# A change to a kernel

A Trainium2 kernel in raw Bass. Each change is traced through the code before it is run; then its result is given, and at the end why.

## The inputs

From the reference program:

~~~python
D_MODEL = 2048
BATCH = 1
SEQ = 256
DEPTH = 1
N_MIXERS = 3
EPS = 1e-6
GLA_HEADS = 4
GLA_DK = D_MODEL // 2
GLA_DV = D_MODEL
GLA_HK = GLA_DK // GLA_HEADS
GLA_HV = GLA_DV // GLA_HEADS
GLA_RANK = 16
GLA_TAU = 16.0
GLA_CHUNK = 64
GLA_IN = 2 * GLA_DK + 2 * GLA_DV + GLA_RANK
POOL_WINDOWS = (2, 4, 8, 16)
POOL_GROUPS = 4
POOL_GW = D_MODEL // POOL_GROUPS
DIFF_HEADS = 8
DIFF_HD = D_MODEL // DIFF_HEADS // 2
DIFF_VD = 2 * DIFF_HD
Q_BLOCK = 128
REL_BUCKETS = 32
REL_MAX_DIST = 128
FFN_HIDDEN = ((8 * D_MODEL + 3 * 256 - 1) // (3 * 256)) * 256
N_GLA = (DEPTH + 2) // N_MIXERS
N_POOL = (DEPTH + 1) // N_MIXERS
N_DIFF = DEPTH // N_MIXERS
D_HEAD = 128
NSA_HEADS = 8
NSA_KV_GROUPS = 2
NSA_Q_PER_KV = NSA_HEADS // NSA_KV_GROUPS
SB_HEADS = 8
MIX_WIDTH = (NSA_HEADS + SB_HEADS) * D_HEAD
NSA_KV_WIDTH = NSA_KV_GROUPS * D_HEAD
IN_WIDTHS = (NSA_HEADS * D_HEAD,) + (NSA_KV_WIDTH,) * 6 + (NSA_HEADS * 3,) + (SB_HEADS * D_HEAD,) * 3
IN_COLS = sum(IN_WIDTHS)
def setup_inputs(seed=0):
    out = dict(first_inputs(seed))
    for name, value in second_inputs(seed + 1).items():
        if name != "x":
            out[name + "_2"] = value
    return out
def setup_inputs(seed=0):
    import zlib
    import numpy as np
    out = dict(_drawn_inputs(seed))
    spreads = {}
    factors = {'gla_b_a': 3.096,
     'gla_g_norm': 5.999,
     't5_table_2': 3.016,
     'norm_mix_2': 5.576,
     'cmp_pos_k_2': 8.0,
     'cmp_pos_v_2': 8.0,
     'norm_mem_q_2': 8.0,
     'norm_mem_kv_2': 8.0,
     'norm_ffn_2': 58.432,
     'norm_final_2': 7.708}
    for name, (base, spread) in spreads.items():
        noise = np.random.default_rng([zlib.crc32(name.encode()), seed]).standard_normal(out[name].shape)
        drawn = base * np.exp(spread * noise) if base else spread * noise
        out[name] = __import__('jax').numpy.asarray(drawn.astype(out[name].dtype))
    for name, factor in factors.items():
        out[name] = (out[name] * factor).astype(out[name].dtype)
    return out
~~~

## The kernel

This version passes the check below. Parts that the changes do not touch are left out, as marked.

~~~python
import math
from contextlib import ExitStack
import numpy as np
import concourse.bass as bass
from concourse import mybir
P = 128
D = 2048
KD = D // P
TOK = 256
TT = TOK // P
GLA_H, GLA_DK, GLA_DV, GLA_RANK = 4, D // 2, D, 16
FFN = ((8 * D + 3 * 256 - 1) // (3 * 256)) * 256
NSA_H, NSA_G, SB_H, DH = 8, 2, 8, 128
NSA_R = NSA_H // NSA_G
CMP_LEN, CMP_STRIDE = 32, 16
N_CMP = (TOK - CMP_LEN) // CMP_STRIDE + 1
BUCKETS, MAX_DIST = 32, 128
MEM_H, N_MEM = 4, 256
PEER_H, PEER_K, PEER_KEYS = 8, 16, 128
PEER_E = PEER_H * PEER_K
# ... lines 21 to 27 left out
CH = 512
TILE = 2048
RING = 4
UNIT = TILE // 2
# ... lines 32 to 37 stand in the diff
DIAGS = 4
N_DENSE = 32
LEAD = 9
BATCH = 16
# ... lines 42 to 96 left out
T_SB = T_CMP + 4
T_OUT2 = T_SB + 24
T_MEM = T_OUT2 + 16
T_MEMO = T_MEM + 12
T_PQ = T_MEMO + 4
N_TILES = T_PQ + 16
TURN_BANKS = {"n0": (6,), "n1": (6, 7), "n2": (6,), "n3": (6, 7), "c00": (6,), "c01": (7,), "n4": (6,), "c10": (7,),
# ... lines 104 to 146 left out
    for tt in range(TT):
# ... lines 148 to 162 left out
def top16(ch, V, rows):
# ... lines 164 to 166 left out
    for s, s2, v, i in rows:
# ... lines 168 to 170 left out
    for s, s2, v, i in rows:
        ch.post(V.max(v[:, 8:16], s2))
    ch.join()
    for s, s2, v, i in rows:
        ch.post(V.max_index(i[:, 8:16], v[:, 8:16], s2))
    ch.join()
def hybrid_block(nc, stream, par, consts, xT, memT, subk, gfin_row, u_tab, v_tab, bias_scratch, bias_rows, out):
# ... lines 178 to 181 left out
    with ExitStack() as ctx:
# ... lines 183 to 185 left out
        def sem(name):
            if name not in sems:
                sems[name] = ctx.enter_context(nc.semaphore(name))
            return sems[name]
        f32r = mybir.dt.float32r
# ... lines 191 to 203 stand in the diff
        GWL, _ = place("GWL", [P, KD, 24], f32r, at + 4 * 128)
        AGL, at = place("AGL", [P, KD, GLA_RANK], f32r, at)
        at += 4 * 256
        ST, at = place("ST", [P, 96], at=at)
        CO, at = place("CO", [P, N_KEPT], at=at)
        PA, at = place("PA", [P, W_KEPT], at=at)
# ... lines 210 to 215 stand in the diff
        def split_views(name, at, tiles):
            h, b = place(name + "_h", [P, tiles, TOK], f32r, ARENA_AT + 4 * at)
            l, b = place(name + "_l", [P, tiles, TOK], f32r, b)
            return h, l, (b - ARENA_AT) // 4
# ... lines 220 to 234 left out
        RS = XR
# ... lines 236 to 242 left out
        TMP, _ = take(a - 8 * P, 8, P)
        QP, KP = QPK[:, 0:8, :], QPK[:, 8:16, :]
        XT = QPK
        YS = QPK.rearrange("p a b -> p (a b)").rearrange("p (t d) -> p t d", d=D)
        YH, YL, _ = split_views("Y", 0, KD)
# ... lines 248 to 251 left out
        GWT, _ = take(a, KD, 24)
        XH1, a = take(a, TT, D)
        AH, AL, _ = split_views("A", a - KD * TOK, 8)
# ... lines 255 to 267 left out
        BLK, _ = take(a, 2, CMP_LEN, 2 * N_CMP)
        HID, _ = take(a, TOK, parts=2 * N_CMP)
        SBF, b = take(a, 2, 2, 384)
        NH, NL, _ = split_views("N", 0, NSA_H)
        L, a = take(a, 2, 4, TOK)
        XH2, _ = take(a, TT, D)
        PT, a = take(a, 2, 1536)
        PTC1, a = take(a, NSA_R, TOK, parts=N_CMP)
        PTC0, _ = take(NSA_H * TOK, NSA_R, TOK, parts=N_CMP)
# ... lines 277 to 280 left out
        GE, _ = place("GE", [P, 4, 4 * N_CMP], at=SMALL_AT)
# ... lines 282 to 286 left out
        XH3, _ = take(a, TT, D)
# ... lines 288 to 291 left out
        MSQ, _ = take(c, 4, CH)
# ... lines 293 to 296 left out
        DGM, _ = place("DGM", [P, TT, P], at=SMALL_AT + 1024)
        PQ, a = take(0, KD, TOK)
        SK, a = take(a, 16, P)
        HN, a = take(a, TT, D)
        XH4, _ = take(a, TT, D)
# ... lines 302 to 304 left out
        JUNK, a = take(a, D)
# ... lines 306 to 308 left out
        DIAG = rstd[:, 2:4, :].rearrange("p a (b c) -> p (a b) c", c=P)
# ... lines 310 to 315 left out
        GA, a = take(a, TT, PEER_E)
# ... lines 317 to 323 left out
        XN = XR
# ... lines 325 to 335 left out
        DENSE_H = [take(0, N_DENSE, P)[0], take(10 * 1024, N_DENSE, P)[0]]
        ONE_HOT = [take(12288, RING_OF[0], P)[0], take(6144, RING_OF[1], P)[0]]
        IA_GATE, _ = take(KD * TOK, 2, BATCH, N_DENSE)
# ... lines 339 to 341 left out
        used = sem("weight_units_multiplied")
# ... lines 343 to 349 left out
        RSTD = {name: ST[:, 40 + 2 * n:42 + 2 * n] for n, name in enumerate(("norm0", "norm1", "norm2", "memn", "norm3", "norm4"))}
# ... lines 351 to 359 left out
        def turn_count(name, j):
            return 8 * TURNED.index(name) + j + 1
# ... lines 362 to 371 left out
        class Chain:
            def __init__(self, eng, name):
                self.eng, self.sem, self.n, self.off = eng, sem(name), 0, 0
            def post(self, ins):
                self.n += 1
                ins.then_inc(self.sem, 1)
# ... lines 378 to 391 left out
        def split_hi(act, u, i=0):
# ... lines 393 to 398 left out
            if u >= UNITS:
# ... lines 400 to 402 left out
                act.wait_ge(used, i * 16 + (last + 1))
                act.wait_ge(sem("gains_in"), 16)
            gain = gain_of(u)
            if gain is None:
                nc.scalar.activation(half_tile(WH, u), raw_half(u), ACT.Copy).then_inc(hi_done, 1)
                return
            nc.scalar.activation(half_tile(WH, u)[:, 0:CH], raw_half(u)[:, 0:CH], ACT.Copy, scale=gain[0])
            nc.scalar.activation(half_tile(WH, u)[:, CH:UNIT], raw_half(u)[:, CH:UNIT], ACT.Copy, scale=gain[1]).then_inc(hi_done, 1)
        def split_lo(dve, u, i=0):
# ... lines 412 to 421 left out
            for d in range(2):
                s = slice(d * CH, (d + 1) * CH)
                ins = nc.vector.scalar_tensor_tensor(out=half_tile(WL, u)[:, s], in0=raw_half(u)[:, s], scalar=gain[d],
                                                     in1=half_tile(WH, u).bitcast(f32)[:, s], op0=ALU.mult, op1=ALU.subtract)
            ins.then_inc(split, 1)
# ... lines 427 to 448 left out
        IN2_AT = [T_IN2 + 4 * n for n in range(5)] + [T_SB + 4 * n for n in range(6)]
        block = ctx.enter_context(nc.Block())
        @block.sync
        def _(sp):
# ... lines 453 to 469 left out
            for s in range(RING):
                sp.wait_ge(used, 2 * (T_CMP + s + 1))
# ... lines 472 to 483 left out
            for n, tile in enumerate(MEM_ORDER):
                sp.wait_ge(split, 2 * (T_MEM + n + 1 - RING))
                sp.dma_start(ring[:, n % RING, :], stream[T_MEM + tile]).then_inc(full[n % RING], 16)
# ... lines 487 to 491 left out
            sp.dma_start(GROW, bass.AP(gfin_row.tensor, 0, [[0, P], [1, D]])).then_inc(sem("gfin_in"), 16)
# ... lines 493 to 499 left out
        def _(pe):
            mm = nc.tensor.matmul
            def three(o, pairs, start, stop):
                for n, (l, r) in enumerate(pairs):
                    last = mm(o, l, r, start=start and n == 0, stop=stop and n == 2)
                return last
            def chunk(c, t, rhs, form, tiles=4, i=0, i_pair=0, ready=None, part=None):
                xh, xl = rhs
                lo, hi = part or (0, tiles)
                if lo == 0:
                    pe.wait_ge(pair_free[c % 2], c // 2 + 1 + i_pair)
                for u in range(int(2 * (t + lo)), int(2 * (t + hi))):
                    if ready and u % 2 == 0:
                        name, count = ready
                        pe.wait_ge(sem(name), count + (u // 2 - t))
                    pe.wait_ge(split, i * 16 + (u + 1))
                    wh, wl = (half_tile(w, u).rearrange("p (k n) -> p k n", k=2) for w in (WH, WL))
                    for k in range(2):
                        kt = 2 * (u - 2 * t) + k
                        first, end = kt == 0, kt == 4 * tiles - 1
                        if form == "T":
                            o = pair_sub(c)
                            for s in range(4):
                                h, l = wh[:, k, s * P:(s + 1) * P], wl[:, k, s * P:(s + 1) * P]
                                last = three(o[:, s, :], ((h, xh[:, kt, :]), (h, xl[:, kt, :]), (l, xh[:, kt, :])),
                                             start=first and s % 2 == 0, stop=end and s % 2 == 1)
                        else:
                            for s in range(TT):
                                last = block_n(c, u, k, kt, s, rhs, first, end)
                    last.then_inc(used, 1)
            def block_n(c, u, k, kt, s, rhs, start, stop):
                xh, xl = rhs
                wh, wl = (half_tile(w, u)[:, k * CH:(k + 1) * CH] for w in (WH, WL))
                h, l = xh[:, kt, s * P:(s + 1) * P], xl[:, kt, s * P:(s + 1) * P]
                return three(pair(c)[:, s, :], ((h, wh), (h, wl), (l, wh)), start=start, stop=stop)
            def turn(name, j, bank, after=None):
                tt, q = j // 4, j % 4
                pe.wait_ge(sem("xhat_act" if q < 2 else "xhat_dve"), tile_count(name, tt))
                if after is not None:
                    pe.wait_ge(sem("norm_split"), turn_count(name, after))
                for k in range(4):
# ... lines 541 to 546 stand in the diff
                mm(ps[:, 7, :], E[:, 0, 0:P], E[:, 0, 0:CH], start=True, stop=True)
            chunk(0, T_GLA_IN, XX, "T", ready=("raw_split", 1))
            pe.wait_ge(sem("consts_in"), 16)
            for j in range(8):
                tt, q = j // 4, j % 4
                if j == 4:
                    chunk(1, T_GLA_IN + 4, XX, "T", part=(0, 1))
# ... lines 554 to 558 left out
            chunk(1, T_GLA_IN + 4, XX, "T", part=(1, 4))
# ... lines 560 to 562 left out
            mm(ps[0:NSA_H, 7, :], PA[0:BUCKETS, W_TAB:W_TAB + NSA_H], GC[0:BUCKETS, C_OH - N_KEPT:C_OH - N_KEPT + 512],
               start=True, stop=True).then_inc(sem("bias_mm"), 1)
            pe.wait_ge(sem("stat_diagonals"), 2)
            for tt in range(TT):
                last = mm(ps[:, 6, tt * P:(tt + 1) * P], ones, DG0[:, tt, :], start=True, stop=True)
            last.then_inc(sem("stat_rows"), 1)
            chunk(2, T_GLA_IN + 8, XX, "T")
            chunk(3, T_GLA_IN + 12, XX, "T")
# ... lines 571 to 655 left out
            chunk(c + 1, T_GLA_OUT + 4, (YH, YL), "N", part=(0, 2))
            for j in range(4, 8):
                turn_x(j)
            chunk(c + 1, T_GLA_OUT + 4, (YH, YL), "N", part=(2, 4))
# ... lines 660 to 665 left out
            def turn_raw(name, q):
                pe.wait_ge(sem("residual_added"), RAW_ADDED[name] + q + 1)
                for tt in range(TT):
                    j = 2 * q + tt
                    if j >= 4:
                        pe.wait_ge(sem("norm_split"), turn_count(name, j - 4))
                    for k in range(4):
                        last = nc.tensor.transpose(ps[:, 4 + j % 4, k * P:(k + 1) * P], XR[:, tt, (4 * q + k) * P:(4 * q + k + 1) * P], ident)
                    last.then_inc(sem("turned"), 1)
            def chunk_raw(name, c, t, form, turns):
                for q in range(4):
# ... lines 677 to 683 stand in the diff
            turn_raw("norm1", 1)
            chunk(c + 3, T_GLA_OUT + 12, (YH, YL), "N", part=(0, 2))
            turn_raw("norm1", 2)
            chunk(c + 3, T_GLA_OUT + 12, (YH, YL), "N", part=(2, 4))
# ... lines 688 to 697 left out
            def gu_chunk(n, i=0):
                chunk(c + n, T_GU + 4 * n, XX, "N", i=i, i_pair=i, part=(0, 1))
                turn_act(n - 1, i)
                chunk(c + n, T_GU + 4 * n, XX, "N", i=i, i_pair=i, part=(1, 4))
            chunk_raw("norm1", c, T_GU, "N", {2: 3})
# ... lines 703 to 712 left out
            def down(j, i=0, first=False):
                if j % 4 == 0:
                    pe.wait_ge(sem("ffn_act_split"), i * 2 + (j // 4 + 1))
                for u in range(2 * (T_DOWN + j), 2 * (T_DOWN + j) + 2):
# ... lines 717 to 720 left out
                    last.then_inc(used, 1)
# ... lines 722 to 732 left out
            for d in range(2):
# ... lines 734 to 737 left out
                last.then_inc(used, 1)
# ... lines 739 to 755 left out
            pe.sem_inc(used, 4)
            banks = [0, 1, 2, 3, 4, 5, 6, 7]
            pe.wait_ge(sem("down_added"), 4)
            turn_first("norm2", banks)
# ... lines 760 to 771 stand in the diff
            def blocks(kv):
                for j in range(4):
                    u = 2 * T_CMP + 4 * kv + j
                    pe.wait_ge(full[u // 2 % RING], 16 * (u // 2 // RING + 1))
                    for l in range(8):
                        last = mm(ps[0:2 * N_CMP, 7, kv * P:(kv + 1) * P], BLK[:, kv, 8 * j + l, :], raw_half(u)[:, l * P:(l + 1) * P],
                                  start=j + l == 0, stop=j == 3 and l == 7)
                    last.then_inc(used, 1)
# ... lines 780 to 791 left out
            def cmp_out():
                pe.wait_ge(sem("cmp_gelu"), 1)
                mm(ps[:, 7, 0:2 * N_CMP], PA[:, W_W2:W_W2 + P], GE[:, 0, 0:2 * N_CMP], start=True, stop=True)
# ... lines 795 to 807 left out
            def cmp_transposes(g, tt):
                pe.wait_ge(sem("cmp_p"), tt + 1)
                bank = TURN_BANKS[f"c{g}{tt}"][0]
# ... lines 811 to 867 left out
            def sb_after(n):
# ... lines 869 to 873 left out
                for j in range(2):
                    o = ps[:, 6 + j, :]
                    f = SBF[:, n % 2, j, :]
                    mm(o[:, 0:TOK], after_mask, f[:, 0:TOK], start=True, stop=False)
                    mm(o[:, P:TOK], ones, f[:, TOK:TOK + P], start=False, stop=False)
                    last = mm(o[:, TOK:TOK + P], after_mask, f[:, TOK:TOK + P], start=False, stop=True)
                last.then_inc(sem("sb_after"), 1)
            def sb_o(n):
# ... lines 882 to 885 left out
                for j in range(2):
                    h = 2 * n + j
                    o, w = ps[:, 4 + n % 2, j * TOK:(j + 1) * TOK], SBZ[:, n % 2, j, :]
                    mm(o, VS[:, 0, h * P:(h + 1) * P], w[:, 0:TOK], start=True, stop=False)
                    last = mm(o[:, P:TOK], VS[:, 1, h * P:(h + 1) * P], w[:, TOK:TOK + P], start=False, stop=True)
# ... lines 891 to 897 stand in the diff
                    cmp_turn()
                if i < 4:
                    nsa_logits(i)
# ... lines 901 to 953 left out
            for j in range(8):
                tt, q = j // 4, j % 4
                if j == 4:
                    chunk(c + 1, T_OUT2 + 4, XX, "N", part=(3, 4))
# ... lines 958 to 962 left out
            def out2_chunk(n):
                chunk(c + n, T_OUT2 + 4 * n, NX, "N", part=(0, 2))
                chunk(c + n, T_OUT2 + 4 * n, XX, "N", part=(2, 4))
# ... lines 966 to 968 left out
            for tt in range(TT):
                last = mm(ps[:, 4, tt * P:(tt + 1) * P], ones, DGM[:, tt, :], start=True, stop=True)
            last.then_inc(sem("stat_rows"), 1)
            chunk(c + 3, T_OUT2 + 12, NX, "N", part=(0, 2))
            chunk(c + 3, T_OUT2 + 12, XX, "N", part=(2, 4))
            c = chunk_of["mem"]
            chunk(c, T_MEM, (MNH, MNL), "T", part=(0, 2), ready=("raw_split", 9))
            pe.wait_ge(sem("stat_rows_read"), 2)
            turn_raw("norm3", 0)
            turn_raw("norm3", 1)
            chunk(c, T_MEM, (MNH, MNL), "T", part=(2, 4), ready=("raw_split", 9))
# ... lines 980 to 986 stand in the diff
            for tt in range(TT):
                for h in range(MEM_H):
                    last = mm(ps[:, 4 + 2 * tt + h // 2, (h % 2) * N_MEM:(h % 2 + 1) * N_MEM],
                              MQ[:, h, tt * P:(tt + 1) * P], MK[:, h, :], start=True, stop=True)
                last.then_inc(sem("mem_logits"), 1)
            chunk(c + 1, T_MEM + 8, (MNH, MNL), "N", part=(2.5, 3.5))
            pe.wait_ge(pair_free[c % 2], (c + 2) // 2 + 2)
            for tt in range(TT):
                if tt:
                    chunk(c + 1, T_MEM + 8, (MNH, MNL), "N", part=(3.5, 4))
# ... lines 997 to 1004 left out
            for h in range(MEM_H):
                o = ps[:, 6 + h // 2, (h % 2) * TOK:(h % 2 + 1) * TOK]
                for st in range(2):
                    last = mm(o, MV[:, st, h * P:(h + 1) * P], MPT[:, st, h, :], start=st == 0, stop=st == 1)
# ... lines 1009 to 1012 left out
            chunk(c, T_MEMO, (MOH, MOL), "N", tiles=1, part=(0, 0.5))
            pe.wait_ge(sem("attention_read"), 8)
            chunk(c, T_MEMO, (MOH, MOL), "N", tiles=1, part=(0.5, 1))
            for n in range(1, 3):
                chunk(c + n, T_MEMO + n, (MOH, MOL), "N", tiles=1)
            turn_raw("norm4", 0)
            chunk(c + 3, T_MEMO + 3, (MOH, MOL), "N", tiles=1)
            turn_raw("norm4", 1)
            c = chunk_of["pq"]
            def scores(tt, j0, j1):
                for j in range(j0, j1):
                    last = mm(ps[:, 4 + j // 4, (j % 4) * P:(j % 4 + 1) * P], PQ[:, j, tt * P:(tt + 1) * P], SK[:, j, :],
                              start=True, stop=True)
                last.then_inc(sem("peer_scores"), 1)
            for n in range(4):
# ... lines 1028 to 1034 stand in the diff
                    pe.wait_ge(sem("pq_ready"), n)
                    scores(0, 4 * n - 4, 4 * n)
            pe.wait_ge(sem("pq_ready"), 4)
            scores(0, 12, 16)
# ... lines 1039 to 1048 left out
            def dense_gates(tt, b):
# ... lines 1050 to 1054 left out
                for k in range(BATCH):
                    last = mm(ps[:, (4, 0)[tt] + b % 2, k * N_DENSE:(k + 1) * N_DENSE], ONE_HOT[tt][:, (BATCH * b + k) % RING_OF[tt], :],
                              IA_GATE[:, n % 2, k, :], start=True, stop=True)
                last.then_inc(sem("dense_h"), 1)
            def dense_rows(n, c):
                pe.wait_ge(sem(f"row_in{n % ROWS}"), 16 * (n // ROWS + 1))
# ... lines 1061 to 1067 stand in the diff
                pe.wait_ge(sem(f"row_in{n % ROWS}"), 16 * (n // ROWS + 1))
                pe.wait_ge(sem("diagonals"), k + 1)
                tt = g // PEER_H
# ... lines 1071 to 1077 stand in the diff
            k = 0
            for n, (tab, g, j) in enumerate(ROW_ORDER):
                if n in TURN_AT:
                    turn_ids(TURN_AT[n])
                if n in BATCH_AT:
                    dense_gates(*BATCH_AT[n])
                if tab == "dense":
                    dense_rows(n, g)
                elif tab == "v" and (ROW_DONE[n][0] == "pe" or n >= FIRST_SHARED):
# ... lines 1087 to 1089 left out
        def _(pool):
            ch = Chain(pool, "pool_chain")
            nc.gpsimd.memset(E[:, 0, 0:CH], 0.0).then_inc(sem("cleared_then_first_sum"), 1)
# ... lines 1093 to 1104 left out
            for n in range(1, 9):
# ... lines 1106 to 1108 left out
                if n == 1:
                    ins = nc.gpsimd.tensor_tensor(KP[:, :, 0:P], QK[:, 8:16, 0:P],
                                                  E[:, 1, :].rearrange("p (a b) -> p a b", b=P), ALU.mult)
                else:
# ... lines 1113 to 1115 left out
                    ins = nc.gpsimd.tensor_tensor(kp, kk, E[:, 1, :].rearrange("p (a m) -> p a m", m=m), ALU.mult)
                ch.mark(ins, "level_factors_ready_k")
            pool.wait_ge(sem("params_in"), 16)
            pool.wait_ge(sem("bias_repeated"), 16)
            pool.dma_start(bass.AP(bias_scratch.tensor, 0, [[KD, P], [1, KD]]), PA[:, W_GFFN:W_GFFN + KD]).then_inc(sem("bias_stored"), 16)
# ... lines 1121 to 1128 left out
            pool.wait_ge(sem("bias_stored"), 32)
            pool.dma_start(GFFN, bass.AP(bias_scratch.tensor, 0, [[0, P], [1, D]])).then_inc(sem("peer_tables_in"), 16)
            last_row = pool.to_reg(PEER_KEYS * PEER_KEYS - 1)
            for n, (tab, g, j) in enumerate(ROW_ORDER):
                if n < 4:
                    pool.wait_ge(split, 2 * (N_TILES - 3 + n))
                elif n == 4:
                    pool.wait_ge(used, 2 * (N_TILES - 2))
                elif n == 6:
                    pool.wait_ge(used, 2 * (N_TILES - 1))
                elif n == 8:
                    pool.wait_ge(used, 2 * N_TILES)
                elif n >= ROWS:
# ... lines 1142 to 1154 stand in the diff
        def _(act):
            ch = Chain(act, "act_chain")
            A = nc.scalar.activation
            W = Splitter(act, split_hi)
# ... lines 1159 to 1161 left out
            def square_part(name, tt, n):
                A(XHAT[name][:, tt, n * CH:(n + 1) * CH], XR[:, tt, n * CH:(n + 1) * CH], ACT.Square,
                  accum_out=SQS[:, tt, n:n + 1]).then_inc(sem("squares"), 1)
            def xhat(name, tt):
                wait_norm(act, "rstd", f"{name}.{tt}")
                A(XHAT[name][:, tt, 0:D // 2], XR[:, tt, 0:D // 2], ACT.Copy, scale=RSTD[name][:, tt:tt + 1]).then_inc(sem("xhat_act"), 1)
# ... lines 1168 to 1174 stand in the diff
            for g in range(4):
                act.wait_ge(sem(f"x_in{g}"), 16)
                A(HH[:, 4 * g:4 * g + 4, :], XT[:, 4 * g:4 * g + 4, :], ACT.Copy).then_inc(sem("raw_leading"), 1)
                if g < 2:
                    W.unit()
                    W.unit()
            for n in range(4):
                W.until(4 * n + 4)
                act.wait_ge(used, 8 * n + 8)
                ch.link(A(QK[:, 4 * n:4 * n + 4, :], pair_sub(n), ACT.Copy))
                act.sem_inc(pair_free[n % 2], 1)
                act.sem_inc(sem("qk_raw"), 1)
                if n == 0:
# ... lines 1188 to 1193 left out
                    for tt in range(TT):
                        A(DG0[:, tt, :], ident, ACT.Copy, scale=RSTD["norm0"][:, tt:tt + 1]).then_inc(sem("stat_diagonals"), 1)
# ... lines 1196 to 1202 left out
            def gla_chunk(n):
                c = 4 + n
                act.wait_ge(used, 8 * c + 8)
                for tt in range(TT):
                    if n < 4:
                        A(VN[:, tt, n * CH:(n + 1) * CH], pair(c)[:, tt, :], ACT.Copy, scale=RSTD["norm0"][:, tt:tt + 1]).then_inc(sem("v_ready"), 1)
                    else:
                        A(RS[:, tt, (n - 4) * CH:(n - 3) * CH], pair(c)[:, tt, :], ACT.Tanh, scale=HS0[:, tt:tt + 1]).then_inc(sem("r_tanh"), 1)
# ... lines 1211 to 1220 left out
            def leading_y(h):
                act.wait_ge(sem("y_turned"), h + 1)
                at = (4, 4, 4, 6)[h]
                A(YH[:, 4 * h:4 * h + 4, :], ps[:, at:at + 2, :].rearrange("p b (s t) -> p (b s) t", t=TOK), ACT.Copy).then_inc(sem("raw_leading"), 1)
# ... lines 1225 to 1252 left out
            for j in range(0, 8, 2):
# ... lines 1254 to 1256 left out
                A(XR[:, j // 4, CH * (j % 4):CH * (j % 4 + 1)], ps[:, 4 + j % 4, :], ACT.Copy).then_inc(sem("x_kept_act"), 1)
# ... lines 1258 to 1260 left out
                for tt in range(TT):
                    square_part(name, tt, n)
            def raw_leading(name, q):
# ... lines 1264 to 1270 stand in the diff
            W.until(T_GLA_OUT + 8)
            raw_squares("norm1", 0)
            raw_squares("norm1", 1)
            W.until(T_GLA_OUT + 10)
            raw_leading("norm1", 0)
            W.until(T_GLA_OUT + 12)
            raw_leading("norm1", 1)
            raw_squares("norm1", 2)
            W.until(T_GLA_OUT + 14)
            raw_leading("norm1", 2)
            W.until(T_GLA_OUT + 16)
            raw_squares("norm1", 3)
            raw_roots("norm1")
            W.until(T_GU + 2)
            raw_leading("norm1", 3)
            c0 = chunk_of["gu"]
            act.sem_inc(sem("ffn_act_kept"), 2)
            def keep_act(n, i=0):
# ... lines 1289 to 1291 left out
                A(AC[:, k:k + 2, :] if isinstance(k, int) else AC[:, bass.ds(k, 2), :],
                  ps[:, 4 + n % 2, :].rearrange("p (s t) -> p s t", t=TOK), ACT.Copy).then_inc(sem("ffn_act_kept"), 1)
            def gu_chunk(n, i=0, first=0):
# ... lines 1295 to 1298 left out
                act.wait_ge(used, i * 16 + 2 * (T_GU + 4 * n + 4))
                act.wait_ge(sem("gu_half"), i * 2 + (n + 1))
                act.wait_ge(sem("params_in"), 16)
                for tt in range(TT):
                    ins = A(TH[:, n % 2, tt, :], pair(c0 + n)[:, tt, 0:CH // 2], ACT.Tanh, scale=HALF_R[:, tt:tt + 1])
                ins.then_inc(c_tanh, 1)
            wait_norm(act, "rstd", "norm1.1")
# ... lines 1306 to 1341 left out
            def in2_copy(n, form):
                W.until(IN2_AT[n] + 4)
                act.wait_ge(used, 2 * (IN2_AT[n] + 4))
# ... lines 1345 to 1350 left out
            A(GTT, ps[0:24, 4, 0:TOK], ACT.Copy).then_inc(sem("gates_kept"), 1)
            act.wait_ge(sem("gates_then_hidden_turned"), 1)
            A(GT, ps[:, 4, TOK:TOK + 128].rearrange("p (a b) -> p a b", b=64)[:, :, 0:24], ACT.Tanh, scale=0.5).then_inc(sem("gates_tanh"), 1)
# ... lines 1354 to 1364 left out
            def cmp_pt(g, tt):
                act.wait_ge(sem("transposes"), turns_until(f"c{g}{tt}"))
                bank = TURN_BANKS[f"c{g}{tt}"][0]
# ... lines 1368 to 1389 left out
            def nsa_o(g):
                act.wait_ge(sem("attention_o"), g + 1)
                A(NH[:, 4 * g:4 * g + 4, :], ps[:, 6:8, :].rearrange("p b (s t) -> p (b s) t", t=TOK), ACT.Copy).then_inc(sem("attention_leading"), 1)
# ... lines 1393 to 1407 left out
            def sb_o(n):
                act.wait_ge(sem("attention_o"), 2 + n + 1)
                A(HH[:, 8 + 2 * n:10 + 2 * n, :], ps[:, 4 + n % 2, :].rearrange("p (s t) -> p s t", t=TOK), ACT.Copy).then_inc(sem("attention_leading"), 1)
# ... lines 1411 to 1481 left out
            for g in range(4):
                A(MNH[:, 4 * g:4 * g + 4, :], ML[:, 4 * g:4 * g + 4, :], ACT.Copy).then_inc(sem("raw_leading"), 1)
# ... lines 1484 to 1486 left out
            for tt in range(TT):
                A(DGM[:, tt, :], ident, ACT.Copy, scale=RSTD["memn"][:, tt:tt + 1]).then_inc(sem("stat_diagonals"), 1)
# ... lines 1489 to 1502 left out
            act.wait_ge(used, 2 * (T_MEM + 10))
# ... lines 1504 to 1517 left out
            for tt in range(TT):
                if tt:
                    act.wait_ge(used, 2 * (T_MEM + 12))
                    for st in range(TT):
                        A(MV[:, st, :], pair(c + 1)[:, st, :], ACT.Copy, scale=RSTD["memn"][:, st:st + 1]).then_inc(sem("mem_v_ready"), 1)
# ... lines 1523 to 1530 left out
            for n in range(2):
                act.wait_ge(sem("attention_o"), 7 + n)
                A(MOH[:, 2 * n:2 * n + 2, :], ps[:, 6 + n, :].rearrange("p (s t) -> p s t", t=TOK), ACT.Copy).then_inc(sem("attention_leading"), 1)
# ... lines 1534 to 1550 left out
            def keep_scores(tt, n):
                act.wait_ge(sem("peer_scores"), 4 * tt + n + 1)
                A(SS[tt][:, 4 * n:4 * n + 4, :], ps[:, 4 + n, :].rearrange("p (b k) -> p b k", k=P), ACT.Copy,
                  scale=RSTD["norm4"][:, tt:tt + 1]).then_inc(sem("scores_kept"), 1)
            for n in range(4):
                W.until(T_PQ + 4 * n + 4)
                act.wait_ge(used, 2 * (T_PQ + 4 * n + 4))
# ... lines 1558 to 1568 left out
            def diagonal(g, j, k):
                act.wait_ge(sem("hidden"), g + 1)
                if k >= DIAGS:
                    act.wait_ge(sem("rows_pe"), DIAG_READ[k - DIAGS])
                at = 16 * (g % PEER_H) + j
                A(DIAG[:, k % DIAGS, :], ident, ACT.Copy, scale=GA[:, g // PEER_H, at:at + 1]).then_inc(sem("diagonals"), 1)
# ... lines 1575 to 1586 left out
            def keep_dense_h(tt, b):
                act.wait_ge(sem("dense_h"), BATCHES * tt + b + 1)
                A(DENSE_H[tt][:, :, b * BATCH:(b + 1) * BATCH],
                  ps[:, (4, 0)[tt] + b % 2, 0:BATCH * N_DENSE].rearrange("p (t a) -> p a t", a=N_DENSE), ACT.Copy).then_inc(sem("dense_h_kept"), 1)
# ... lines 1591 to 1616 left out
        def _(dve):
# ... lines 1618 to 1620 left out
            def rest(whole, lead, low, counter):
                V.tensor_tensor(low, whole, lead.bitcast(f32), ALU.subtract).then_inc(sem(counter), 1)
            def mean(name, cols, parts, squares):
# ... lines 1624 to 1626 left out
                ch.mark(V.tensor_scalar(cols, cols, 1.0 / D, EPS, ALU.mult, ALU.add), "means_ready")
# ... lines 1628 to 1630 left out
            def norm_tile(name, tt):
                r = RSTD[name][:, tt:tt + 1]
                mean(f"{name}.{tt}", r, SQS[:, tt, :], ("squares", 8 + 8 * TURNED.index(name) + SQUARES_DONE[name][tt]))
                inverse(f"{name}.{tt}", r)
                dve.sem_inc(sem("rstd_ready"), 1)
                V.tensor_scalar(XHAT[name][:, tt, D // 2:D], XR[:, tt, D // 2:D], r, None, ALU.mult).then_inc(sem("xhat_dve"), 1)
            def rest_turned(name, j, bank):
# ... lines 1638 to 1644 stand in the diff
                x = XR[:, :, n * CH:(n + 1) * CH]
                ch.mark(V.tensor_tensor(x, x, pair(c + n), ALU.add), "residual_added")
                dve.sem_inc(pair_free[(c + n) % 2], 1)
            def rest_raw(name, q):
                for tt in range(TT):
# ... lines 1650 to 1656 stand in the diff
                wait_norm(dve, "roots", f"{name}.1")
                ch.link(V.reciprocal(RSTD[name], RSTD[name]))
                if name == "norm1":
                    ch.link(V.tensor_scalar(HALF_R, RSTD[name], 0.5, None, ALU.mult))
                    ch.link(V.tensor_tensor(HALF_R2, HALF_R, RSTD[name], ALU.mult))
                if name == "norm3":
# ... lines 1663 to 1665 left out
            for g in range(4):
                dve.wait_ge(sem("raw_leading"), g + 1)
                s = slice(4 * g, 4 * g + 4)
                rest(XT[:, s, :], HH[:, s, :], HL[:, s, :], "raw_split")
# ... lines 1670 to 1674 left out
            ch.link(V.tensor_tensor(AGT, GP[:, 0:KD * GLA_RANK].rearrange("p (k r) -> p k r", r=GLA_RANK),
                                    PA[:, W_G0:W_G0 + KD].rearrange("p (k a) -> p k a", a=1).to_broadcast([P, KD, GLA_RANK]), ALU.mult))
# ... lines 1677 to 1734 left out
            def level_q(n):
# ... lines 1736 to 1738 left out
                if n == 1:
                    ins = V.tensor_tensor(QP[:, :, P:TOK], QK[:, 0:8, P:TOK], E[:, 0, :].rearrange("p (a b) -> p a b", b=P), ALU.mult)
                else:
# ... lines 1742 to 1744 left out
                    ins = V.tensor_tensor(qp, qq, E[:, 0, :].rearrange("p (a m) -> p a m", m=m), ALU.mult)
                ch.mark(ins, "level_factors_ready_q")
            def level_sum(n):
                dve.wait_ge(sem("level_scores"), n + 1)
                bank = 4 + 2 * (n % 2)
# ... lines 1750 to 1822 left out
            for j in range(1, 8, 2):
# ... lines 1824 to 1826 left out
                V.tensor_copy(XR[:, j // 4, CH * (j % 4):CH * (j % 4 + 1)], ps[:, 4 + j % 4, :]).then_inc(sem("x_kept_dve"), 1)
# ... lines 1828 to 1848 left out
            def gu_chunk(n, i=0, first=0):
# ... lines 1850 to 1859 left out
                for tt in range(TT):
                    ins = V.scalar_tensor_tensor(out=G2U[:, n % 2, tt, :], in0=G2U[:, n % 2, tt, :], scalar=HALF_R2[:, tt:tt + 1],
                                                 in1=u[:, tt, :], op0=ALU.mult, op1=ALU.mult)
                ins.then_inc(sem("ffn_act_ready"), 1)
# ... lines 1864 to 1869 left out
            def act_batch(b, i=0):
                if b >= 2:
                    dve.wait_ge(used, i * 16 + 2 * (T_DOWN + 4 * (b - 1)))
# ... lines 1873 to 1902 left out
                norm_tile("norm2", tt)
# ... lines 1904 to 1928 left out
            dve.wait_ge(used, 2 * (T_CMP + 4))
# ... lines 1930 to 2080 left out
            dve.wait_ge(used, 2 * (T_MEM + 4))
# ... lines 2082 to 2123 left out
            def choose(g, units=0):
# ... lines 2125 to 2148 left out
                ch.post(V.scalar_tensor_tensor(out=ID, in0=ia, scalar=float(PEER_KEYS), in1=ib, op0=ALU.mult, op1=ALU.add))
                ch.post(V.tensor_scalar(SKIP, ia, float(N_DENSE), float(PEER_KEYS * PEER_KEYS), ALU.is_lt, ALU.mult))
# ... lines 2151 to 2156 left out
            W.until(T_PQ + 8)
            choose(0, units=2)
            W.until(T_PQ + 10)
            choose(1, units=2)
            W.until(T_PQ + 13)
            choose(2, units=2)
            W.until(T_PQ + 16)
            def dve_row(tab, g, j):
                n = ROW_AT[tab, g, j]
                tt, at = g // PEER_H, 16 * (g % PEER_H) + j
                done = ROW_DONE[n][1]
                dve.wait_ge(sem(f"row_in{n % ROWS}"), 16 * (n // ROWS + 1))
# ... lines 2169 to 2179 stand in the diff
            def hidden(g, done):
                return HI[:, g // PEER_H, 16 * (g % PEER_H):16 * (g % PEER_H) + 16]
            def poly(g, done):
                dve.wait_ge(sem("rows_dve"), done)
# ... lines 2184 to 2187 left out
            def finish(g, done):
# ... lines 2189 to 2195 left out
                gathered = GA[:, tt, 16 * h:16 * h + 16]
# ... lines 2197 to 2281 left out
    for at, g in ((W_G0, w["norm_g"][0, 0]), (W_G1, w["norm_g"][0, 1]), (W_GMIX, w["norm_mix_2"][0]),
                  (W_GMQ, w["norm_mem_q_2"][0]), (W_GMKV, w["norm_mem_kv_2"][0]), (W_GFFN, w["norm_ffn_2"][0])):
# ... lines 2284 to 2322 left out
~~~

## The check

Each version is built for the chip and then run in the instruction-level simulator with its race detector on. The run must end, and the outputs must be finite and agree with the reference within bounds. A version can fail by a data race, a semaphore race, a deadlock, NaN or inf, wrong values, a read of memory that it has not written, or a refusal by the build. The simulator fills memory that was never written with NaN and refuses most reads of bytes that still belong to an earlier tile.

## Change 1, to the kernel above

~~~diff
--- before.py
+++ after.py
@@ -32,6 +32,7 @@
 UNITS = 4
 HALF = D // 2
 ROWS = 12
+LOW_ROWS = 8
 GROUPS = TT * PEER_H
 EARLY = 3
 SLOTS = [0, 1, 2, 3, 8, 10, 4, 6, 5, 7, 9, 11]
@@ -191,13 +192,10 @@
         at = SB_START
         def place(name, shape, dt=f32, at=at):
             return nc.alloc_sbuf_tensor_at(name, shape, dt, offset=at), at + 4 * int(np.prod(shape[1:]))
-        rows, _ = place("rows", [P, ROWS, D])
+        low_rows, _ = place("low_rows", [P, LOW_ROWS, D])
         ring, at = place("ring", [P, RING, TILE], at=at)
         WH, at = place("WH", [P, UNITS, UNIT], f32r, at)
         WL, at = place("WL", [P, UNITS, UNIT], f32r, at)
-        HL, at = place("HL", [P, KD, TOK], f32r, at)
-        HH, at = place("HH", [P, KD, TOK], f32r, at)
-        XR, at = place("XR", [P, TT, D], at=at)
         SMALL_AT = at
         GWH, _ = place("GWH", [P, KD, 24], f32r, at)
         AGH, at = place("AGH", [P, KD, GLA_RANK], f32r, at)
@@ -210,6 +208,16 @@
         rstd, at = place("rstd", [P, 4, TOK], at=at)
         ps = ctx.enter_context(nc.psum_tensor("ps", [P, 8, 512], f32))
         at += (SB_START + 4 * RING * TILE - at) % 2048
+        EARLIER = 224
+        high_rows, _ = place("high_rows", [P, ROWS - LOW_ROWS, D], at=at)
+        HLT, b = place("HLT", [P, KD, TOK], f32r, at - EARLIER)
+        HHT, _ = place("HHT", [P, KD, TOK], f32r, b)
+        HL, at = place("HL", [P, KD, TOK], f32r, at)
+        HH, at = place("HH", [P, KD, TOK], f32r, at)
+        XR, at = place("XR", [P, TT, D], at=at)
+        def row_tile(n):
+            slot = SLOTS[n % ROWS]
+            return low_rows[:, slot, :] if slot < LOW_ROWS else high_rows[:, slot - LOW_ROWS, :]
         N_ARENA = (SB_END - at) // 4
         ARENA_AT = at
         arena, _ = place("arena", [P, N_ARENA], at=at)
@@ -541,6 +549,7 @@
                     last = nc.tensor.transpose(ps[:, bank, k * P:(k + 1) * P], XHAT[name][:, tt, (4 * q + k) * P:(4 * q + k + 1) * P], ident)
                 last.then_inc(sem("turned"), 1)
             XX = (HH, HL)
+            XXT = (HHT, HLT)
             pe.wait_ge(sem("gains_in"), 16)
             pe.wait_ge(sem("cleared_then_first_sum"), 1)
             for _ in range(7):
@@ -677,7 +686,7 @@
                     if q in turns:
                         turn_raw(name, turns[q])
                     pe.wait_ge(sem("norm_split"), turn_count(name, 2 * q + 1))
-                    chunk(c, t, XX, form, part=(q, q + 1))
+                    chunk(c, t, XXT if form == "T" else XX, form, part=(q, q + 1))
             chunk(c + 2, T_GLA_OUT + 8, (YH, YL), "N", part=(0, 2))
             turn_raw("norm1", 0)
             chunk(c + 2, T_GLA_OUT + 8, (YH, YL), "N", part=(2, 4))
@@ -760,12 +769,12 @@
             pe.wait_ge(sem("down_added"), 8)
             turn_second("norm2", banks)
             for k in range(4):
-                chunk(c, IN2_AT[0], XX, "T", ready=("norm_split", turn_count("norm2", (2, 2, 3, 4)[k])), part=(k, k + 1))
+                chunk(c, IN2_AT[0], XXT, "T", ready=("norm_split", turn_count("norm2", (2, 2, 3, 4)[k])), part=(k, k + 1))
             for n, form in list(enumerate("TTTTN"))[1:]:
-                chunk(c + n, IN2_AT[n], XX, form)
+                chunk(c + n, IN2_AT[n], XXT, form)
             pe.wait_ge(sem("small_weights"), 4)
             for k in range(KD):
-                last = three(ps[0:24, 4, 0:TOK], ((GWH[:, k, :], HH[:, k, :]), (GWH[:, k, :], HL[:, k, :]), (GWL[:, k, :], HH[:, k, :])),
+                last = three(ps[0:24, 4, 0:TOK], ((GWH[:, k, :], HHT[:, k, :]), (GWH[:, k, :], HLT[:, k, :]), (GWL[:, k, :], HHT[:, k, :])),
                              start=k == 0, stop=k == KD - 1)
             last.then_inc(sem("gate_logits"), 1)
             pe.wait_ge(sem("blocks_then_hidden_ready"), 1)
@@ -891,7 +900,7 @@
                 last.then_inc(sem("attention_o"), 1)
             def in2_part(i, lo, hi):
                 n = 5 + i // 2
-                chunk(c + n, IN2_AT[n], XX, "T" if n < 9 else "N", part=(lo, hi))
+                chunk(c + n, IN2_AT[n], XXT, "T" if n < 9 else "N", part=(lo, hi))
             for i in range(11):
                 in2_part(i, 2 * (i % 2), 2 * (i % 2) + 2)
                 if i == 0:
@@ -980,7 +989,7 @@
             turn_raw("norm3", 2)
             turn_raw("norm3", 3)
             chunk(c + 1, T_MEM + 4, (MNH, MNL), "N", part=(0, 2))
-            chunk(c + 2, T_MEM + 6, XX, "T", ready=("norm_split", turn_count("norm3", 7) - 3))
+            chunk(c + 2, T_MEM + 6, XXT, "T", ready=("norm_split", turn_count("norm3", 7) - 3))
             chunk(c + 1, T_MEM + 8, (MNH, MNL), "N", part=(2, 2.5))
             pe.wait_ge(sem("mem_k_ready"), 1)
             pe.wait_ge(sem("mem_q_ready"), 1)
@@ -1028,7 +1037,7 @@
                 if n == 0:
                     chunk_raw("norm4", c, T_PQ, "T", {1: 2, 2: 3})
                 else:
-                    chunk(c + n, T_PQ + 4 * n, XX, "T")
+                    chunk(c + n, T_PQ + 4 * n, XXT, "T")
                 if n == 0:
                     pe.wait_ge(sem("peer_tables_in"), 32)
                 else:
@@ -1061,7 +1070,7 @@
                 pe.wait_ge(sem("dense_h_kept"), TT * BATCHES)
                 for tt in range(TT):
                     for q in range(4):
-                        last = mm(ps[:, 4 * tt + q, :], DENSE_H[tt][:, c, :], rows[:, SLOTS[n % ROWS], q * CH:(q + 1) * CH],
+                        last = mm(ps[:, 4 * tt + q, :], DENSE_H[tt][:, c, :], row_tile(n)[:, q * CH:(q + 1) * CH],
                                   start=tt == 0 and c == 0, stop=tt == 0 and c == N_DENSE - 1)
                 last.then_inc(sem("rows_pe"), 1)
             def gathered_rows(n, g, k):
@@ -1071,7 +1080,7 @@
                 mine = [r for r, (tab, h, j) in enumerate(ROW_ORDER) if tab == "v" and h // PEER_H == tt and ROW_DONE[r][0] == "pe"]
                 ends = mine[-1:] * 2 + ([N_ROWS - 1] if tt else mine[-1:]) * 2
                 for q in range(2 if n >= FIRST_SHARED else 0, 4):
-                    last = mm(ps[:, 4 * tt + q, :], DIAG[:, k % DIAGS, :], rows[:, SLOTS[n % ROWS], q * CH:(q + 1) * CH],
+                    last = mm(ps[:, 4 * tt + q, :], DIAG[:, k % DIAGS, :], row_tile(n)[:, q * CH:(q + 1) * CH],
                               start=n == mine[0], stop=n == ends[q])
                 last.then_inc(sem("rows_pe"), 1)
             pe.wait_ge(sem("scores_kept"), 8)
@@ -1142,13 +1151,13 @@
                     by, count = ROW_DONE[n - ROWS]
                     pool.wait_ge(sem(f"rows_{by}"), count)
                 if tab == "dense":
-                    pool.dma_start(rows[:, SLOTS[n % ROWS], :], v_tab[g * PEER_KEYS:(g + 1) * PEER_KEYS, :]).then_inc(sem(f"row_in{n % ROWS}"), 16)
+                    pool.dma_start(row_tile(n), v_tab[g * PEER_KEYS:(g + 1) * PEER_KEYS, :]).then_inc(sem(f"row_in{n % ROWS}"), 16)
                     continue
                 if tab == "u" and j == 0:
                     pool.wait_ge(sem("experts_ready"), g + 1)
                 at = (g // PEER_H) * PEER_E + 16 * (g % PEER_H) + j
                 nc.gpsimd.indirect_dma_start(
-                    out=rows[:, SLOTS[n % ROWS], :], out_offset=None, in_=u_tab if tab == "u" else v_tab,
+                    out=row_tile(n), out_offset=None, in_=u_tab if tab == "u" else v_tab,
                     in_offset=bass.IndirectOffsetOnAxis(ap=(IDU if tab == "u" else IDV)[:, at:at + 1], axis=0),
                     bounds_check=last_row, oob_is_err=False).then_inc(sem(f"row_in{n % ROWS}"), 16)
         @block.scalar
@@ -1168,7 +1177,7 @@
             def leading(name, j, bank):
                 tt, q = j // 4, j % 4
                 act.wait_ge(sem("turned"), turn_count(name, j))
-                A(HH[:, 4 * q:4 * q + 4, tt * P:(tt + 1) * P], ps[:, bank, :].rearrange("p (k t) -> p k t", t=P), ACT.Copy).then_inc(sem("norm_leading"), 1)
+                A(HHT[:, 4 * q:4 * q + 4, tt * P:(tt + 1) * P], ps[:, bank, :].rearrange("p (k t) -> p k t", t=P), ACT.Copy).then_inc(sem("norm_leading"), 1)
             act.sem_inc(pair_free[0], 1)
             act.sem_inc(pair_free[1], 1)
             act.wait_ge(sem("gains_in"), 16)
@@ -1264,7 +1273,7 @@
                 for tt in range(TT):
                     j = 2 * q + tt
                     act.wait_ge(sem("turned"), turn_count(name, j))
-                    A(HH[:, 4 * q:4 * q + 4, tt * P:(tt + 1) * P], ps[:, 4 + j % 4, :].rearrange("p (k t) -> p k t", t=P), ACT.Copy).then_inc(sem("norm_leading"), 1)
+                    A((HH if name == "norm1" else HHT)[:, 4 * q:4 * q + 4, tt * P:(tt + 1) * P], ps[:, 4 + j % 4, :].rearrange("p (k t) -> p k t", t=P), ACT.Copy).then_inc(sem("norm_leading"), 1)
             def raw_roots(name):
                 for tt in range(TT):
                     root(f"{name}.{tt}", RSTD[name][:, tt:tt + 1])
@@ -1638,7 +1647,7 @@
                 tt, q = j // 4, j % 4
                 dve.wait_ge(sem("norm_leading"), turn_count(name, j))
                 s = (slice(None), slice(4 * q, 4 * q + 4), slice(tt * P, (tt + 1) * P))
-                rest(ps[:, bank, :].rearrange("p (k t) -> p k t", t=P), HH[s], HL[s], "norm_split")
+                rest(ps[:, bank, :].rearrange("p (k t) -> p k t", t=P), HHT[s], HLT[s], "norm_split")
             def add_chunk(c, t, n, per):
                 W.until(t + per * (n + 1))
                 dve.wait_ge(used, 2 * (t + per * (n + 1)))
@@ -1650,7 +1659,8 @@
                     j = 2 * q + tt
                     dve.wait_ge(sem("norm_leading"), turn_count(name, j))
                     s = (slice(None), slice(4 * q, 4 * q + 4), slice(tt * P, (tt + 1) * P))
-                    rest(ps[:, 4 + j % 4, :].rearrange("p (k t) -> p k t", t=P), HH[s], HL[s], "norm_split")
+                    h, l = (HH, HL) if name == "norm1" else (HHT, HLT)
+                    rest(ps[:, 4 + j % 4, :].rearrange("p (k t) -> p k t", t=P), h[s], l[s], "norm_split")
             def raw_norm(name):
                 for tt in range(TT):
                     mean(f"{name}.{tt}", RSTD[name][:, tt:tt + 1], SQS[:, tt, :], ("squares", 8 + 8 * TURNED.index(name) + SQUARES_DONE[name][tt]))
@@ -2169,11 +2179,11 @@
                 if done > 1:
                     dve.wait_ge(sem("rows_dve"), done - 1)
                 if tab == "u":
-                    ins = V.tensor_tensor_reduce(out=JUNK, in0=rows[:, SLOTS[n % ROWS], :], in1=HN[:, tt, :], scale=1.0, scalar=0.0,
+                    ins = V.tensor_tensor_reduce(out=JUNK, in0=row_tile(n), in1=HN[:, tt, :], scale=1.0, scalar=0.0,
                                                  op0=ALU.mult, op1=ALU.add, accum_out=HI[:, tt, at:at + 1])
                 else:
                     s = slice(0, HALF if n >= FIRST_SHARED else D)
-                    ins = V.scalar_tensor_tensor(out=XN[:, tt, s], in0=rows[:, SLOTS[n % ROWS], s], scalar=GA[:, tt, at:at + 1],
+                    ins = V.scalar_tensor_tensor(out=XN[:, tt, s], in0=row_tile(n)[:, s], scalar=GA[:, tt, at:at + 1],
                                                  in1=XN[:, tt, s], op0=ALU.mult, op1=ALU.add)
                 ins.then_inc(sem("rows_dve"), 1)
                 return done
~~~

### Trace

1. Hunks in order.
   - h1 adds `LOW_ROWS = 8`.
   - h2 replaces `rows` [P,12,2048] by `low_rows` [P,8,2048], and takes HL, HH and XR out from before the small tables.
   - h3 puts `high_rows` [P,4,2048] at `at`, puts HLT and HHT 224 bytes lower, then HL, HH and XR at `at`, and adds `row_tile`.
   - h4 adds `XXT = (HHT, HLT)`.
   - h5, h6, h7, h8 and h9 make PE read HHT/HLT in the "T" chunks and the gate matmuls of norm2, norm3 and norm4.
   - h10, h11 and h12 use `row_tile(n)` for the PE row operands and the Pool DMA destinations.
   - h13 and h14 make ScalarE write HHT in `leading` and in `raw_leading`, except for norm1.
   - h15 and h16 make VectorE read HHT and write HLT likewise.
   - h17 uses `row_tile(n)` for the VectorE rows.
   - No semaphore count changes anywhere.

2. Low half of the map. `ring` is 4·2048·4 = 32768 bytes; WH and WL are 4·1024·4 = 16384 each; together 65536. `low_rows` is 8·2048·4 = 65536 and starts at SB_START, so slots 0-3 lie on `ring`, 4-5 on WH and 6-7 on WL. It ends exactly at SMALL_AT and reaches no small table.

3. High half, counting from B, the aligned `at`.
   - HL is [B, B+16384) and HH is [B+16384, B+32768). One k-tile is 256·4 = 1024 bytes.
   - `high_rows` is [B, B+32768): slot 8 at B, 9 at B+8192, 10 at B+16384, 11 at B+24576.
   - HLT starts at B-224 and HHT at B+16160. So HLT tile k is at B-224+1024k, and HHT tile k at B+16160+1024k.
   - Before the change, slot 8 was exactly HL tiles 0-7 and slot 10 exactly HH tiles 0-7. With the shifted views those edges no longer meet.

4. Question: do the 224 bytes below B hit `rstd`? The padding is `(SB_START + 4 * RING * TILE - at) % 2048`. The printed sizes give 65536+3072+384+4096 bytes plus 4·(N_KEPT+W_KEPT). Both constants are in left-out lines, so the padding cannot be formed here, and nothing is concluded from it.

5. Question: does every reader use the name that was written?
   - The first input and norm1 write HH/HL, and the GLA-in and gu chunks read XX. `turn_raw("norm1")` feeds `raw_leading` with `HH if name == "norm1"`, and `rest_raw` picks the same pair.
   - norm2 goes through `leading` and `rest_turned`, now HHT/HLT, and the IN2 chunks, gates and `in2_part` read XXT.
   - norm3 and norm4 write HHT/HLT; T_MEM+6 and T_PQ read XXT, and `chunk_raw` for norm4 has form "T".
   - The stick-breaking output is written to `HH[:, 8 + 2 * n:10 + 2 * n, :]` and read by OUT2 as XX. The names agree.

6. Question: can a norm3 write to HHT tile 0 (B+16160 on) damage HL tile 15's last 224 bytes while OUT2 still reads them? PE issues `chunk(c + 3, T_OUT2 + 12, XX, "N", part=(2, 4))` before `turn_raw("norm3", 0)`, and ScalarE writes only after `turned`. The Trainium skill's TensorE page says matmuls start and complete in program order, so the increment follows those reads. This crossing is ordered.

7. The row DMAs into slots 8 and 10. SLOTS is [0,1,2,3,8,10,4,6,5,7,9,11], so n=0..3 take `ring`, n=4 takes slot 8, n=5 takes slot 10, n=6 and 7 take slots 4 and 6, n=8 and 9 take 5 and 7, n=10 takes 9 and n=11 takes 11. Pool's gate for n=4 is `pool.wait_ge(used, 2 * (N_TILES - 2))`; n=5 adds no wait of its own in this chain and stands behind the same one. N_TILES = T_PQ+16, so the value is 2·(T_PQ+14).

8. What that value means on PE. The last chunk is `chunk(c + n, T_PQ + 4 * n, XXT, "T")` with n=3, t = T_PQ+12, u from 2T_PQ+24 to 2T_PQ+31. Each unit ends with `last.then_inc(used, 1)` and covers `kt = 2 * (u - 2 * t) + k`.
   - First trip, u=2T_PQ+24: kt 0, 1.
   - Fourth trip, u=2T_PQ+27: kt 6, 7, after which `used` is 2T_PQ+28 = 2·(T_PQ+14).
   - Fifth trip, u=2T_PQ+28: kt 8, 9. Last trip: kt 14, 15.

   So the gate opens when kt 0-7 are finished and kt 8-15 are still to be read.

9. Bytes at that moment. Row 4 writes `row_tile(4)` = high_rows[:,0,:] = [B, B+8192). HLT tile 8 is [B-224+8192, B-224+9216) = [B+7968, B+8992). The intersection is [B+7968, B+8192): 224 bytes, columns 0-55 of HLT tile 8. Row 5 writes [B+16384, B+24576), and HHT tile 8 is [B+24352, B+25376): columns 0-55 again. The fifth trip reads both through `xh[:, kt, :]` and `xl[:, kt, :]` at kt=8, for all four s.

10. Could another wait order them? If row 4 is a "u" row with j==0, Pool also waits `experts_ready`. The count that `choose(0)` supplies comes on VectorE behind `W.until(T_PQ + 8)`, that is, around splitting and before the last chunk. PE's fifth trip waits only for `split`, and nothing there holds Pool. Rows 0-3 wait on `split` values up to 2·N_TILES, which is the weight split, ahead of PE's multiplication and not behind it. The contents of ROW_ORDER are left out, but no printed wait places row 4 behind unit 2T_PQ+28 on `used`. The DMA and the matmul at kt=8 therefore have no order between them.

11. Rows 10 and 11 (slots 9 and 11) follow n=8's wait `used` ≥ 2·N_TILES, when every HLT/HHT read is done. Slots 4 and 6 at n=6 wait for 2·(N_TILES-1), as their unit buffers require, and are not shifted. Later row reuse goes through ROW_DONE counts that did not change. Row operands keep shape [128,2048] or a slice of it, in SBUF, legal for PE, VectorE and DMA.

12. Weighing. The padding below B stays open and could add a second overlap with `rstd`. The certain fault is step 9: rows 4 and 5 write the first 56 columns of HLT and HHT tile 8 while the last T_PQ chunk may still have to read them. Wrong scores could follow on some timings, but the unordered write against a read is met first and is visible to a race detector on any schedule. Forecast: a data race in SBUF.

Verdict before the run: it fails with a data race (chance of passing: 6 in 100).

### Result

The version failed with a data race.

~~~text
RaceCondition: Single-core race (core 0)
WRITE(high_rows_61) without proper synchronization with prior op READ(HLT_62) which is PE instruction #9482, but this WRITE is only synchronized with PE instructions through #9471. The current op is SDMA packets on SWDGE queue 0 (qPoolDynamic) engines 0,1,2,3,4,5,6,7,8,9,10,11,12,13,14,15 (#12 on engine 0).
Prior Instruction I-8216 :  PE Matmult out=[dt.float32@ps_set+1792:[[4096, 128], [1, 256]]] in=[dt.float32r@HLT_62_set+2048:[[4096, 128], [1, 256]], dt.float32r@WH_51_set+384:[[4096, 128], [1, 128]]] start_tensor_calc=False stop_tensor_calc=False tile_size=(128, 128) tile_position=(0, 0) 
Current Instruction I-9920 :  PL DMACopy wait:S[weight_units_multiplied]>=580 out=[dt.float32@high_rows_61_set:[[8192, 128], [1, 2048]]] in=[dt.float32@peer_u_set:[[2048, 16384], [1, 2048]], dt.uint32@arena_67_set+19589:[[20958, 128], [1, 1]], R[Pool_val_16383_9908]] queue=qPoolDynamic mode=Copy oob_is_err=False cce_op=AluOpType.bypass single_packet=False ant_dge_precooked=False  update:S[row_in4]+=16
~~~

## Trying a fix

Steps 8 and 9 found it: the write to `high_rows_61` is row 4 (`row_in4`), released at 580 = 2·(T_PQ+14); the read `HLT_62_set+2048` is kt=8 at s=3. A count one higher covers that unit and, through Pool's order, row 5.

~~~diff
--- before.py
+++ after.py
@@ -1143,5 +1143,5 @@
                     pool.wait_ge(split, 2 * (N_TILES - 3 + n))
                 elif n == 4:
-                    pool.wait_ge(used, 2 * (N_TILES - 2))
+                    pool.wait_ge(used, 2 * (N_TILES - 2) + 1)
                 elif n == 6:
                     pool.wait_ge(used, 2 * (N_TILES - 1))
~~~

At 581 the fifth unit, kt 8 and 9, has finished, so neither slot 8 nor slot 10 still holds bytes that PE will read. PE reaches 581 without needing row 4, so no deadlock is expected, and the wait at n=6 is still higher. The increment not counted comes later on PE. What remains open is the padding under HLT, that is, an overlap with `rstd`. That is judged unlikely. Chance of passing: 87 in 100.

The patched version passed the check.

The pass confirms that a count one higher orders rows 4 and 5 behind the kt 8 reads; no chip ran it. The patch cures the fault and keeps the whole change. It gives up the overlap of those two row loads with the fifth unit of the last chunk. `EARLIER = 224` set to 0 would be another place, at the price of the shift. The forecast's doubt about `rstd` rested on left-out lines; no wrong values showed.

## Why change 1 failed

The deciding rule is that a write must be ordered behind every earlier read of its bytes. By the Trainium skill's DMA page, any semaphore wait happens on the issuing sequencer before dispatch, so Pool's count is what holds the row back. Before the change, slots 8 and 10 ended exactly where tile 7 of HL and HH ended, and the count covered both. After it, each ends 224 bytes into tile 8 of HLT or HHT, which the count does not cover. On a chip, table data could be read as low parts; this was not run.

The trace in hindsight. The forecast was right, and steps 7 to 9 decided it. The message names the pair for row 4; row 5 against HHT tile 8 follows from the same arithmetic but is not named, and the patched version's later wait covers both. Step 4 rested on the left-out N_KEPT and W_KEPT; the patched version keeps the layout and passed, so no conflict with `rstd` was reported, though the padding itself stays unknown. Step 10 left ROW_ORDER open and guessed at `choose(0)` for `experts_ready`. The message shows row 4 as an indirect read of `peer_u`. Step 1 is incomplete: h6 and h7 also give XXT to the IN2 chunks of form "N"; step 5 counts them.

To carry over. When a buffer is shifted against another that reuses its bytes, recompute which tiles each overwriting slot now shares bytes with, at both of its edges, and check that its waits order it behind every earlier access of those bytes.
